# A change to a kernel

A Trainium2 kernel in Tile. Each change is traced through the code before it is run; then its result is given, and at the end why.

## The inputs

From the reference program:

~~~python
D_MODEL = 2048
BATCH = 1
SEQ = 256
DEPTH = 2
N_MIXERS = 2
N_MLA_LAYERS = (DEPTH + 1) // 2
N_SSM_LAYERS = DEPTH // 2
D_FF = 4 * D_MODEL
RMS_EPS = 1e-6
MLA_HEADS = 16
QK_NOPE_DIM = 128
QK_ROPE_DIM = 64
QK_HEAD_DIM = QK_NOPE_DIM + QK_ROPE_DIM
V_HEAD_DIM = 128
Q_LORA_RANK = 512
KV_LORA_RANK = 512
MLA_IN_DIM = Q_LORA_RANK + KV_LORA_RANK + QK_ROPE_DIM
ROPE_THETA = 10000.0
Q_BLOCK = 128
SSM_EXPAND = 2
SSM_D_INNER = SSM_EXPAND * D_MODEL
SSM_HEAD_DIM = 64
SSM_HEADS = SSM_D_INNER // SSM_HEAD_DIM
SSM_GROUPS = 8
SSM_HEADS_PER_GROUP = SSM_HEADS // SSM_GROUPS
SSM_STATE = 128
SSM_CONV_WIDTH = 4
SSM_CHUNK = 256
SSM_CONV_DIM = SSM_D_INNER + 2 * SSM_GROUPS * SSM_STATE
SSM_IN_DIM = SSM_D_INNER + SSM_CONV_DIM + SSM_HEADS
kernel_name = "hybrid_mla_mamba2_sqrelu_trunk"
~~~

The reference program's inputs, by name, type and shape:

~~~text
x: float32 [1, 256, 2048]
positions: int32 [1, 256]
mix_norm_g: float32 [2, 2048]
mlp_norm_g: float32 [2, 2048]
mlp_w_in: float32 [2, 2048, 8192]
mlp_w_out: float32 [2, 8192, 2048]
mla_w_in: float32 [1, 2048, 1088]
mla_q_norm_g: float32 [1, 512]
mla_w_uq: float32 [1, 512, 3072]
mla_kv_norm_g: float32 [1, 512]
mla_w_ukv: float32 [1, 512, 4096]
mla_qk_norm_q: float32 [1, 192]
mla_qk_norm_k: float32 [1, 192]
mla_w_o: float32 [1, 2048, 2048]
ssm_w_in: float32 [1, 2048, 10304]
ssm_conv_w: float32 [1, 4, 6144]
ssm_conv_b: float32 [1, 6144]
ssm_dt_bias: float32 [1, 64]
ssm_a_log: float32 [1, 64]
ssm_d: float32 [1, 64]
ssm_norm_g: float32 [1, 4096]
ssm_w_out: float32 [1, 4096, 2048]
~~~

## The kernel

This version passes the check below. Parts that the changes do not touch are left out, as marked.

~~~python
import math
from contextlib import ExitStack
import numpy as np
import concourse.bacc as bacc
import concourse.bass as bass
import concourse.tile as tile
from concourse import bass_utils, mybir
F32 = mybir.dt.float32
F32R = mybir.dt.float32r
I32 = mybir.dt.int32
AF = mybir.ActivationFunctionType
ALU = mybir.AluOpType
AX = mybir.AxisListType
PSUM = bass.MemoryType.PSUM
# ... lines 15 to 40 left out
class Unit:
    def __init__(self, key, nk, n, loads, make):
        self.key, self.nk, self.n, self.loads, self.make = key, nk, n, loads, make
class Load:
    def __init__(self, pool, src):
        self.pool, self.src, self.tile = pool, src, None
class Flow:
    def __init__(self, nc, pools, seq, ahead):
        self.nc, self.pools, self.ahead = nc, pools, ahead
        self.units = [u for entry in seq for u in entry(self)]
        self.loaded, self.done, self.at = 0, 0, 0
        self.split = {}
    def fetch(self, ld, cuts=None, beside=None):
        n = ld.src.shape[-1]
        ld.tile = self.pools[ld.pool].tile([P, 1024], F32, tag=ld.pool, name=f"w{ld.pool}{self.loaded}")
# ... lines 56 to 59 left out
    def load(self, upto, cuts=None, beside=None):
        while self.loaded < min(upto, len(self.units)):
# ... lines 62 to 64 left out
    def halves(self, raw, n, step=None):
        nc = self.nc
        h = self.pools["wh"].tile([P, 1024], F32R, tag="wh", name=f"wh{self.done}")
        lo = self.pools["wl"].tile([P, 1024], F32R, tag="wl", name=f"wl{self.done}")
# ... lines 69 to 73 left out
    def narrow_halves(self, raw):
        nc = self.nc
        out = []
        for q, p in enumerate(("wh", "wl")):
            t = self.pools[p].tile([P, 1024], F32R, tag=p, name=f"{p}{self.done}")
            v = t.rearrange("p (k r n) -> p k r n", r=2, n=64)
            w = raw.rearrange("p (k n) -> p k n", n=64)[:, 8 * q:8 * q + 8]
            nc.scalar.activation(v[:, :, 0], w, AF.Copy)
            nc.vector.tensor_tensor(v[:, :, 1], w, v[:, :, 0].bitcast(F32), ALU.subtract)
            out.append(t)
        return out
    def convert(self, upto):
        while self.done < min(upto, len(self.units)):
            self.load(self.done + 1)
            self.split[self.done] = self.units[self.done].make()
            self.done += 1
    def next(self, key):
        j, u = self.at, self.units[self.at]
        assert u.key == key, (u.key, key)
        self.load(j + 1 + self.ahead[0])
        self.convert(j + 1 + self.ahead[1])
        self.at += 1
        return u, self.split.pop(j)
    def more(self, key):
        return self.at < len(self.units) and self.units[self.at].key == key
    def piece(self, key):
        while True:
            u, (h, lo) = self.next(key)
            n = u.nk * u.n
            end = not self.more(key)
            yield (u.nk, h[:, :n].rearrange("p (k n) -> p k n", k=u.nk),
                   lo[:, :n].rearrange("p (k n) -> p k n", k=u.nk), end)
            if end:
                return
def classical(key, src, nk=4, n=512):
    def units(flow):
        out = []
        if n == 64:
            ld = Load("raw", src)
            return [Unit(key, nk, n, [ld], lambda: flow.narrow_halves(ld.tile))]
        for k in range(0, nk, 2):
            ld = Load("raw", src[:, k * n:(k + 2) * n])
            first = key == ("ain", "c", 0)
            out.append(Unit(key, 2, n, [ld], lambda ld=ld, f=first: flow.halves(ld.tile, 2 * n, 512 if f else None)))
        return out
    return units
def part(key, src):
    def units(flow):
        ld = Load("raw", src)
        return [Unit(key, 2, 512, [ld], lambda: flow.halves(ld.tile, 1024))]
    return units
def seven(layer, p, src):
    state = {}
    def quarter(d, i, j):
        return src[2 * i + d // 2, 2 * p + j][:, (d % 2) * 1024:(d % 2) * 1024 + 1024]
    def unit(flow, name, d):
        nc = flow.nc
        st = state.setdefault(d, {})
        add = lambda out, a, b: nc.vector.tensor_tensor(st[out].tile, st[a].tile, st[b].tile, ALU.add)
        halves = lambda q: flow.halves(st[q].tile, 1024)
        def make():
            if name == "N7":
                add("b22", "b12", "b22")
                out = halves("b22")
                if d in LATE5:
                    nc.gpsimd.dma_start(st["b12"].tile, quarter(d, 0, 0), accum_op=ALU.add)
                return out
            if name == "N5" and d not in LATE5:
                add("b12", "b11", "b12")
                return halves("b12")
            if name == "N6":
                add("b11", "b11", "b22")
                out = halves("b11")
                nc.gpsimd.dma_start(st["b11"].tile, quarter(d, 1, 0), accum_op=ALU.add)
                return out
            return halves({"M1": "b11", "N4": "b11", "N5": "b12"}.get(name, name))
        def load(k, pool, q):
            st[k] = Load(pool, quarter(d, *q))
            return st[k]
        loads = {"M1": lambda: [load("b11", "rx", (0, 0))],
                 "N7": lambda: [load("b12", B12, (0, 1)), load("b22", "raw", (1, 1))],
# ... lines 155 to 160 stand in the diff
        nc = self.nc
        pool = lambda name, bufs, **kw: ctx.enter_context(tc.tile_pool(name=name, bufs=bufs, **kw))
        self.c = pool("const", 1)
        self.st = pool("stat", 24)
        self.res = pool("res", 1)
        self.xtp = pool("xt", 8)
        self.k4 = pool("k4", 8)
        self.s2 = pool("s2", 8)
        self.gb = pool("gb", 2)
        self.wp = {"raw": pool("raw", 6), "wh": pool("wh", 4), "wl": pool("wl", 4)}
        self.queue, self.pump = [], None
        self.nsm = 0
        self.uid = 0
    def name(self, s):
        self.uid += 1
        return f"{s}_{self.uid}"
    def banks(self, ctx, *sizes):
        pools = [ctx.enter_context(self.tc.tile_pool(name=name, bufs=n, space=PSUM, reuse_waits="tile"))
                 for name, n in zip(("acc", "sm", "yp"), sizes)]
        self.acc, self.sm, self.yp = pools + pools[-1:] * (3 - len(pools))
    def ps(self, pool, name):
        return pool.tile([P, 512], F32, tag=pool.name, name=self.name(name))
    def later(self, n, fn):
        self.queue.append([n, fn])
    def tick(self):
        ready = []
        for e in self.queue:
            e[0] -= 1
        ready = [e for e in self.queue if e[0] < 0]
        self.queue = [e for e in self.queue if e[0] >= 0]
        for e in ready:
            e[1]()
        if self.pump:
            self.pump()
    def drain(self):
        while self.queue:
            self.tick()
    def stat(self, n):
        return self.st.tile([P, 16], F32, tag="st", name=self.name("st"))[:, :n]
    def scratch(self):
        return self.s2.tile([P, 512], F32, tag="s2", name=self.name("s2"))
    def acc_tile(self):
        return self.ps(self.acc, "acc")
    def bank(self, wide=True):
        if wide == "acc":
            return self.acc_tile()
        self.nsm += 1
        if wide and self.nsm % 2:
            return self.ps(self.yp, "yp")
        return self.ps(self.sm, "sm")
    def ktile(self, pool, dt=F32R):
        return pool.tile([P, 4, 256], dt, tag=pool.name, name=self.name(pool.name))
    def rsqrt(self, ssq, n, width, eps=EPS, scale=None):
        nc = self.nc
        r = self.stat(n)
        if width:
            ssq, v = self.stat(n), ssq
            nc.gpsimd.tensor_scalar(ssq, v, 1.0 / width, eps, ALU.mult, ALU.add)
        nc.gpsimd.tensor_tensor(r, ssq, self.mhalf[:, :n], ALU.pow)
        return r
    def square_sum(self, src, acc, scale=1.0):
        n = src.shape[-1]
        junk = self.scratch()
        self.nc.scalar.activation(junk[:, :n], src, AF.Square, scale=scale, accum_out=acc)
    def split_out(self, h, lo, src):
        self.nc.scalar.activation(h, src, AF.Copy)
        self.nc.vector.tensor_tensor(lo, src, h.bitcast(F32), ALU.subtract)
    def transposes(self, src, h, lo, t, wide=True):
        sl = slice(t * P, (t + 1) * P)
        self.transposed(src, h[:, :, sl], lo[:, :, sl], wide)
    def transposed(self, src, h, lo, wide=True):
        b = self.bank(wide)
        for j in range(4):
            self.nc.tensor.transpose(b[:, j * P:(j + 1) * P], src[:, j * P:(j + 1) * P], self.ident)
        self.split_out(h, lo, b.rearrange("p (k n) -> p k n", k=4))
    def block(self, keys, lhs, n=512, accs=None, first=True, last=True, mid=()):
        nc = self.nc
        if accs is None:
# ... lines 239 to 268 left out
    def narrow_block(self, key, tiles, then, lag=1):
        nc = self.nc
        w = [t.rearrange("p (k n) -> p k n", n=P) for t in self.flow.next(key)[1]]
        acc = self.bank(False)
        for kt in range(16):
            for i in range(2):
                nc.tensor.matmul(acc[:, :256], w[kt // 8][:, kt % 8], tiles[kt // 4][i][:, kt % 4],
                                 start=kt == 0 and i == 0, stop=kt == 15 and i == 1)
        s = self.scratch()
        nc.vector.tensor_copy(s[:, :256], acc[:, :256])
        def fold():
            b = self.bank(False)
# ... lines 281 to 286 left out
    def from_tiles(self, tiles, off=0):
# ... lines 288 to 298 left out
        t = self.gb.tile([P, 512], F32, tag="gb", name=self.name("gb"))
# ... lines 300 to 324 left out
    def set_rstd(self, ssq):
# ... lines 326 to 328 left out
        keep = self.rs_pool[self.phase % 2]
        self.phase += 1
        self.nc.gpsimd.tensor_copy(keep[:, 0:2], r)
        self.nc.gpsimd.tensor_scalar(keep[:, 2:4], r, 0.5, None, ALU.mult)
        self.rs = [keep[:, t:t + 1] for t in range(2)]
        self.rsh = [keep[:, 2 + t:3 + t] for t in range(2)]
# ... lines 335 to 338 left out
    def start(self, seq):
# ... lines 340 to 347 left out
        bank = self.ps(self.sm, "warmed")
        for _ in range(WARM):
            nc.tensor.matmul(bank, warm[:, :P], warm, start=True, stop=True)
# ... lines 351 to 395 left out
        for n, at in enumerate(X_AT):
            self.later(at, lambda n=n: stats(n))
    def mlp(self, layer, gain):
        with ExitStack() as ctx:
            self.banks(ctx, 4, 2, 2)
            mp = ctx.enter_context(self.tc.tile_pool(name="mlp", bufs=1, reuse_waits="tile"))
            for name, n in (("rx", 4), ("ry", 1)):
                self.flow.pools[name] = ctx.enter_context(self.tc.tile_pool(name=name, bufs=n, reuse_waits="tile"))
            self.flow.ahead = (4, 3)
            self.mlp_body(mp, layer, gain)
    def combinations(self, mp, xa):
        nc = self.nc
        f, S = {}, {}
        def whole(i, t):
            pool = "rx" if len(f) < 3 else "ry"
            f[i, t] = self.flow.pools[pool].tile([P, 1024], F32, tag=pool, name=self.name("xf"))
# ... lines 412 to 422 left out
        def one():
# ... lines 424 to 426 left out
            put("N5", a22, mp)
            f["s1"] = a22
        def two():
            put("N7", less(f[0, 1], f[0, 1], f[0, 0]), mp)
            put("N6", less(f[0, 0], f[0, 0], f["s1"]), mp)
# ... lines 432 to 436 left out
    def mlp_body(self, mp, layer, gain):
# ... lines 438 to 454 left out
        S, steps = self.combinations(mp, xa)
        S["M1"], S["N4"], S["M2"] = xa[0, 0], xa[1, 1], xa[1, 0]
        out, bank, v, count = {}, {}, {}, {}
        due = []
        at = [0.0, 0.0]
# ... lines 460 to 477 left out
        def after(name, p):
            if name == "M1":
                v["m1"] = self.scratch()
                nc.scalar.activation(v["m1"], bank["M1"], AF.Copy)
            elif name in ("N5", "N6"):
# ... lines 483 to 486 left out
                sub(w, bank["N6"], v["m1"])
                plus(c, bank["N5"], w)
                plus(w, bank["N7"], w)
                plus(e, bank["N7"], c)
                v["w"], v["c"] = w, c
                turn(relu_in_place(e, 1), p, 1, 1, TR[0])
            elif name == "N4":
                sub(v["w"], bank["N4"], v["w"])
                turn(relu_in_place(v["w"], 1), p, 0, 1, TR[1])
            elif name == "M2":
                plus(v["m1"], bank["M2"], v["m1"])
                turn(relu_in_place(v["m1"], 0), p, 0, 0, TR[2])
            elif name == "N3":
                plus(v["c"], bank["N3"], v["c"])
# ... lines 501 to 505 left out
        for tok in tokens:
            key = (tok[0], layer) + tok[1:]
            if tok[0] == "s":
# ... lines 509 to 512 left out
                if count.setdefault(name, 0) % 4 == 0:
                    pool = self.sm if name == "N7" else self.acc
                    bank[name] = pool.tile([P, 512], F32, tag=pool.name, name=self.name("st"))
                count[name] += 1
                self.products([bank[name]], key, lambda k, t: [x[:, k] for x in S[name]], d,
# ... lines 518 to 521 left out
            elif tok[0] == "c":
                _, p, j, o = tok
                if o == 0:
                    out["c"] = pair_of_banks(self.yp if j else self.acc)
# ... lines 526 to 534 left out
            else:
                _, p, nb, o = tok
                if o == 0:
                    out[nb] = pair_of_banks(self.yp)
# ... lines 539 to 551 left out
            accs = self.block(keys, lhs_u(7))
            if gain is not None:
                self.finalize(nb, accs)
            else:
                for t in range(2):
                    self.result(t, nb, slice(0, 512), accs[t])
        if gain is not None:
            self.boundary_end()
    def result(self, t, nb, cols, acc):
        x = self.x[t][nb][:, cols]
        self.nc.vector.tensor_tensor(x, acc[:, cols], x, ALU.add)
        self.nc.sync.dma_start(self.out[t * P:(t + 1) * P, nb * 512 + cols.start:nb * 512 + cols.stop], x)
    def last_block(self, keys, lhs):
        units = [(wh, wl) for key in keys for nk, wh, wl, end in self.flow.piece(key)]
        for t, cols in ((0, slice(0, 512)), (1, slice(0, 256)), (1, slice(256, 512))):
            acc = self.acc_tile()
            for i, (wh, wl) in enumerate(units):
                for q in range(2):
                    ah, al = lhs(2 * i + q, t)
                    for a, w in ((ah, wh), (al, wh), (ah, wl)):
                        self.nc.tensor.matmul(acc[:, cols], a, w[:, q, cols], start=i + q == 0 and w is wh and a is ah,
                                              stop=i == len(units) - 1 and q == 1 and w is wl)
            self.result(t, 3, cols, acc)
    def rope_tables(self, mp):
        nc = self.nc
        self.cc = mp.tile([P, 4, 64], F32, name="cc")
        self.ss = mp.tile([P, 4, 64], F32, name="ss")
        posf = self.stat(2)
        nc.vector.tensor_copy(posf, self.pos)
        ang = mp.tile([P, 2, 2, 32], F32, name="ang")
        inv = self.cst[:, C_INV:C_INV + 32]
        raw = mp.tile([P, 2, 32], F32, name="angr")
        for t in range(2):
            nc.vector.tensor_scalar(raw[:, t], inv, posf[:, t:t + 1], None, ALU.mult)
        hi = mp.tile([P, 2, 32], F32R, name="angh")
        nc.vector.tensor_copy(hi, raw)
        nc.vector.tensor_copy(ang[:, 0], hi.bitcast(F32))
        nc.vector.tensor_tensor(ang[:, 1], raw, hi.bitcast(F32), ALU.subtract)
        a2 = ang.rearrange("p a t f -> p (a t f)")
        tot = mp.tile([P, 128], F32, name="angs")
        pr = mp.tile([P, 128], F32, name="angp")
        rd = mp.tile([P, 128], F32, name="angq")
        def fraction(v, c=MAGIC):
            nc.vector.tensor_scalar(rd, v, c, c, ALU.add, ALU.subtract)
            nc.vector.tensor_tensor(v, v, rd, ALU.subtract)
        parts = inv_two_pi_parts()
        nc.vector.tensor_scalar(tot, a2, parts[4], None, ALU.mult)
        nc.vector.tensor_scalar(pr, a2, parts[3], None, ALU.mult)
        nc.vector.tensor_tensor(tot, tot, pr, ALU.add)
        for i in (2, 1, 0):
            nc.vector.tensor_scalar(pr, a2, parts[i], None, ALU.mult)
            if i == 0:
                fraction(pr, 2 * MAGIC)
            fraction(pr)
            nc.vector.tensor_tensor(tot, tot, pr, ALU.add)
        fraction(tot)
        f = tot[:, 0:64]
        nc.vector.tensor_tensor(f, tot[:, 0:64], tot[:, 64:128], ALU.add)
        nc.vector.tensor_scalar(rd[:, 0:64], f, MAGIC, MAGIC, ALU.add, ALU.subtract)
        nc.vector.tensor_tensor(f, f, rd[:, 0:64], ALU.subtract)
        nc.vector.tensor_scalar(f, f, 0.4999999, -0.4999999, ALU.min, ALU.max)
        self.later(3, lambda: self.rope_trig(mp, f, pr))
    def rope_trig(self, mp, f, pr):
        nc = self.nc
        sn = pr[:, 0:64]
        cs = pr[:, 64:128]
        with self.tc.issue_after(self.flow.last.ins):
            nc.scalar.activation(sn, f, AF.Sin, scale=2 * math.pi)
            nc.scalar.activation(cs, f, AF.Sin, scale=math.pi)
        nc.vector.tensor_tensor(cs, cs, cs, ALU.mult)
        nc.vector.tensor_scalar(cs, cs, -2.0, 1.0, ALU.mult, ALU.add)
        sn3 = sn.rearrange("p (t f) -> p t f", t=2)
        cs3 = cs.rearrange("p (t f) -> p t f", t=2)
        for h in range(2):
            cv = self.cc.rearrange("p (t h) f -> p t h f", t=2)[:, :, h, :]
            sv = self.ss.rearrange("p (t h) f -> p t h f", t=2)[:, :, h, :]
            nc.gpsimd.tensor_copy(cv[:, :, 0:32], cs3)
# ... lines 629 to 635 stand in the diff
        a = mp.tile([P, 4, 64], F32, tag="ropea", name=self.name("ra"), bufs=1).rearrange("p (t h) f -> p t h f", t=2)[:, :, 0:m]
        b = mp.tile([P, 4, 64], F32, tag="ropeb", name=self.name("rb"), bufs=1).rearrange("p (t h) f -> p t h f", t=2)[:, :, 0:m]
        nc.gpsimd.tensor_tensor(a, x, cc, ALU.mult)
        nc.gpsimd.tensor_tensor(b[:, :, :, 0:32], x[:, :, :, 32:64], ss[:, :, :, 0:32], ALU.mult)
        nc.gpsimd.tensor_tensor(b[:, :, :, 32:64], x[:, :, :, 0:32], ss[:, :, :, 32:64], ALU.mult)
        nc.gpsimd.tensor_tensor(x, a, b, ALU.add)
    def latent(self, accs, gain, tiles):
        nc = self.nc
        ssq = self.stat(2)
        for t in range(2):
            self.square_sum(accs[t], ssq[:, t:t + 1], scale=self.rs[t])
        r = self.rsqrt(ssq, 2, 512)
        r2 = self.stat(2)
        nc.vector.tensor_tensor(r2, r, self.rs_pool[(self.phase - 1) % 2][:, 0:2], ALU.mult)
        g = self.gain_tile(gain)
        fns = []
        for t in range(2):
            cn = self.scratch()
            nc.vector.scalar_tensor_tensor(cn, accs[t], r2[:, t:t + 1], g, ALU.mult, ALU.mult)
            fns.append(lambda t=t, cn=cn: self.transposes(cn, tiles[0], tiles[1], t))
        return fns
    def mla(self, gain):
        nc, d = self.nc, self.d
        with ExitStack() as ctx:
            mp = ctx.enter_context(self.tc.tile_pool(name="mla", bufs=1, reuse_waits="tile"))
            self.mla_body(mp, gain)
    def mla_body(self, mp, gain):
        nc, d = self.nc, self.d
        cq = [mp.tile([P, 4, 256], F32R, name=f"cq{i}") for i in range(2)]
        ckv = [mp.tile([P, 4, 256], F32R, name=f"ckv{i}") for i in range(2)]
        mask = mp.tile([P, 384], F32, name="mask")
        def setup():
            nc.gpsimd.memset(mask[:, P:256], 0.0)
            for o in (0, 256):
                nc.scalar.activation(mask[:, o:o + P], self.cst[:, C_MQ:C_MQ + P], AF.Copy)
            self.rope_tables(mp)
        self.later(2, setup)
        xT = self.from_tiles(self.xT)
        accs = self.block([("ain", "c", q) for q in range(4)], xT)
        for fn in self.latent(accs, d["kvg"], ckv):
            self.later(3, fn)
        accs = self.block([("ain", "q", q) for q in range(4)], xT)
        lat = self.latent(accs, d["qg"], cq)
        kro = mp.tile([P, 2, 64], F32, name="kro")
        krss = mp.tile([P, 4], F32, name="krss")
        kraw = mp.tile([P, 2, 64], F32, name="kraw")
        def k_rope(b):
            for t in range(2):
                nc.vector.tensor_scalar(kraw[:, t], b[:, t * 64:(t + 1) * 64], self.rs[t], None, ALU.mult)
                for h in range(2):
                    self.square_sum(kraw[:, t], krss[:, 2 * t + h:2 * t + h + 1], scale=HD ** -0.5)
                nc.vector.tensor_tensor(kro[:, t], kraw[:, t], self.cst[:, C_GK + 128:C_GK + 192], ALU.mult)
            nc.vector.tensor_scalar(krss, krss, EPS, None, ALU.add)
        self.narrow_block(("ain", "r", 0), self.xT, k_rope)
        gq = self.cst[:, C_GQ:C_GQ + HD]
        gk = self.cst[:, C_GK:C_GK + HD]
        cqT, ckvT = self.from_tiles([cq]), self.from_tiles([ckv])
        oT = [(self.ktile(self.k4), self.ktile(self.k4)) for _ in range(4)]
        U = [dict() for _ in range(UNITS)]
        def s0q(u):
            U[u]["q"] = self.block([("uq", u)], cqT, n=384)
        def q_stats(u):
            accs = U[u]["q"]
            ssq = self.stat(4)
            for t in range(2):
                for h in range(2):
                    self.square_sum(accs[t][:, h * HD:(h + 1) * HD], ssq[:, 2 * t + h:2 * t + h + 1])
            U[u]["qr"] = self.rsqrt(ssq, 4, HD)
        def q_norm(u):
            accs, r = U[u]["q"], U[u]["qr"]
            qn = mp.tile([P, 2, 2 * HD], F32, tag="qn", name=f"qn{u}", bufs=2)
            for turned in (True, False):
                for t in range(2):
                    for h in range(2):
                        o, i, n = (256 + h * 64, P, 64) if turned else (h * P, 0, P)
                        nc.vector.scalar_tensor_tensor(qn[:, t, o:o + n], accs[t][:, h * HD + i:h * HD + i + n],
                                                       r[:, 2 * t + h:2 * t + h + 1], gq[:, i:i + n], ALU.mult, ALU.mult)
                if turned:
                    self.rope(mp, qn[:, :, 256:384].rearrange("p t (h f) -> p t h f", h=2))
            U[u]["qn"] = qn
        def s0kv(u, mid=()):
            accs = self.block([("ukv", u)], ckvT, mid=mid)
            v = mp.tile([P, 2, 2, P], F32, tag="v", name=f"v{u}", bufs=3)
# ... lines 719 to 726 left out
        def k_norm(u):
            accs, r = U[u]["kv"], U[u]["kr"]
            kn = mp.tile([P, 2, 2 * HD], F32, tag="kn", name=f"kn{u}", bufs=2)
# ... lines 730 to 736 left out
        def s1(u, name):
            src = U[u][name + "n"]
            dst = self.ktile(self.xtp, F32)
            for i in range(2):
                b = self.bank()
# ... lines 742 to 747 left out
                v = b[:, :parts * 256].rearrange("p (k n) -> p k n", k=parts)
                if (i == 0) == (name == "q"):
                    nc.vector.tensor_copy(dst[:, 2 * i:2 * i + parts], v)
                else:
                    nc.scalar.activation(dst[:, 2 * i:2 * i + parts], v, AF.Copy)
            U[u][name + "T"] = dst
        def s2(u):
            qT, kT = U[u]["qT"], U[u]["kT"]
            p = self.ktile(self.xtp, F32).rearrange("p a b -> p (a b)")
            mx, nm, sm, rc = self.stat(4), self.stat(4), self.stat(4), self.stat(4)
            spans = ((0, P), (P, 384))
            parts = ((0, P), (P, 256))
            bs = [self.bank() for h in range(2)]
            for h in range(2):
                for o, n in parts:
                    nc.tensor.matmul(bs[h][:, o:o + n], qT[:, h, o:o + P], kT[:, h, :n], start=o == 0, stop=False,
                                     skip_group_check=o > 0)
            for o, n in parts:
                for h in range(2):
                    r = slice(64 * h, 64 * h + 64)
                    nc.tensor.matmul(bs[h][:, o:o + n], qT[r, 2, o:o + P], kT[r, 2, :n], start=False, stop=True,
                                     skip_group_check=o > 0)
            for h in range(2):
                b = bs[h]
                for i, (a, z) in enumerate(spans):
                    j = 2 * h + i
                    nc.vector.tensor_tensor_reduce(p[:, h * 384 + a:h * 384 + z], b[:, a:z], mask[:, a:z], 1.0, LEAST,
                                                   ALU.add, ALU.max, mx[:, j:j + 1])
                U[u]["nm"] = nc.vector.tensor_scalar(nm[:, 2 * h:2 * h + 2], mx[:, 2 * h:2 * h + 2], -SCALE, None, ALU.mult)
                for i, (a, z) in enumerate(spans):
                    j = 2 * h + i
                    v = p[:, h * 384 + a:h * 384 + z]
                    nc.scalar.activation(v, v, AF.Exp, bias=nm[:, j:j + 1], scale=SCALE, accum_out=sm[:, j:j + 1])
                nc.vector.reciprocal(rc[:, 2 * h:2 * h + 2], sm[:, 2 * h:2 * h + 2])
                for i, (a, z) in enumerate(spans):
                    j = 2 * h + i
                    nc.vector.tensor_scalar(p[:, h * 384 + a:h * 384 + z], p[:, h * 384 + a:h * 384 + z], rc[:, j:j + 1],
                                            None, ALU.mult)
            U[u]["p"] = p
        def s3(u):
            p = U[u]["p"]
            pT = self.ktile(self.xtp, F32).rearrange("p a b -> p (a b)")
            for h in range(2):
                b = self.bank()
                for i in range(3):
                    nc.tensor.transpose(b[:, i * P:(i + 1) * P], p[:, h * 384 + i * P:h * 384 + (i + 1) * P], self.ident)
                if h == 0:
                    nc.vector.tensor_copy(pT[:, 0:384], b[:, 0:384])
                else:
                    nc.scalar.activation(pT[:, 384:768], b[:, 0:384], AF.Copy)
            U[u]["pT"] = pT
        def s4(u):
            pT, v = U[u]["pT"], U[u]["v"]
            b = self.bank()
            for h in range(2):
                o = h * 256
                nc.tensor.matmul(b[:, o:o + 256], v[:, 0, h], pT[:, h * 384:h * 384 + 256], start=True, stop=False)
                nc.tensor.matmul(b[:, o + P:o + 256], v[:, 1, h], pT[:, h * 384 + 256:h * 384 + 384], start=False, stop=True)
            h, lo = oT[u // 2]
            k = (u % 2) * 2
            self.split_out(h[:, k:k + 2], lo[:, k:k + 2], b.rearrange("p (k n) -> p k n", k=2))
            U[u].clear()
        lhs = self.from_tiles(oT)
        wo = lambda nb, qs: [("wo", q, nb) for q in qs]
        def wob(nb, q, accs=None):
            return self.block(wo(nb, [q]), self.from_tiles(oT, 4 * q), accs=accs, first=q == 0, last=q == 3)
        s0kv(0, lat)
        self.rope(mp, kro.unsqueeze(2))
        s0q(0)
        q_stats(0)
        k_norm(0)
        s0q(1)
        q_norm(0)
        q_stats(1)
        s0kv(1)
        q_norm(1)
        k_norm(1)
        a0 = a1 = None
# ... lines 826 to 831 stand in the diff
            elif u == UNITS - 2:
                a0 = wob(0, 0)
            else:
                wob(0, 2, a0)
            if u:
                s4(u - 1)
            s2(u)
            if u + 2 < UNITS:
                with self.tc.issue_after(U[u]["nm"].ins):
                    q_norm(u + 2)
                s0kv(u + 2)
            elif u == UNITS - 2:
                wob(0, 1, a0)
            else:
                self.boundary_begin(gain, True)
                a1 = wob(1, 0)
            s3(u)
            if u + 2 < UNITS:
                k_norm(u + 2)
        wob(1, 1, a1)
        s4(UNITS - 1)
        wob(1, 2, a1)
        wob(0, 3, a0)
        self.finalize(0, a0)
        wob(1, 3, a1)
        self.finalize(1, a1)
        for nb in (2, 3):
            self.finalize(nb, self.block(wo(nb, range(4)), lhs))
        self.boundary_end()
    def ssm(self, gain):
        with ExitStack() as ctx:
            self.banks(ctx, 4, 4)
            sp = ctx.enter_context(self.tc.tile_pool(name="ssm", bufs=1, reuse_waits="tile"))
            dp = ctx.enter_context(self.tc.tile_pool(name="cum", bufs=1, space=bass.MemoryType.DRAM))
            self.ssm_body(sp, dp, gain)
    def ssm_body(self, sp, dp, gain):
        nc, d, cst = self.nc, self.d, self.cst
        lhs_x = self.from_tiles(self.xT)
        xT, rs = self.xT, self.rs
        dt = sp.tile([P, 2, 64], F32, name="dt")
        cumT = sp.tile([P, 2, 64], F32, name="cumT")
        edge = sp.tile([P, 2, 64], F32, name="edge")
        cumD = dp.tile([32, 2 * S], F32, name="cumD")
        cb, fm, xg, xd, yT, ws = {}, {}, {}, {}, {}, {}
        ready, gated = set(), set()
        cm, decayed, brought, asked, last, turn_of = {}, {}, {}, set(), [-99.0], [0]
        at, due = [0.0, 0.0], []
        count = [0]
        def when(us, fn):
            count[0] += 1
            due.append((at[0] + us, count[0], fn))
        def small(us, fn, gap=2.6):
            at[1] = max(at[0] + us, at[1] + gap)
            when(at[1] - at[0], fn)
        def move(us):
            at[0] += us
            while due and min(due)[0] <= at[0]:
                e = min(due)
                due.remove(e)
                e[2]()
        heads_of = lambda v: v.rearrange("p (h f) -> p h f", h=8)
        spread = lambda v, g: v[:, 8 * g:8 * g + 8].unsqueeze(2).to_broadcast([P, 8, 64])
        diagonal = lambda: cst[:, C_TRI:C_TRI + P]
        def evac(accs):
            ev = []
            for t in range(2):
                e = self.scratch()
                nc.scalar.activation(e, accs[t], AF.Copy, scale=rs[t])
                ev.append(e)
            return ev
        def conv(ev, ct, dst, after, lag=8):
            def half(j):
                b = self.ps(self.sm, "sm")
                for k in range(2):
                    for t in range(2):
                        o = k * 256 + t * P
                        nc.tensor.transpose(b[:, o:o + P], ev[t][:, (2 * j + k) * P:(2 * j + k + 1) * P], self.ident)
                at[0] += 0.45
                a = self.scratch()
                for k in range(2):
                    c = ct + 2 * j + k
                    wc = lambda i: cst[:, C_CW + 4 * c + i:C_CW + 4 * c + i + 1]
                    v, o = b[:, k * 256:(k + 1) * 256], a[:, k * 256:(k + 1) * 256]
                    nc.scalar.activation(o, v, AF.Identity, bias=cst[:, C_CB + c:C_CB + c + 1], scale=wc(3))
                    for i in (2, 1, 0):
                        m = 3 - i
                        nc.vector.scalar_tensor_tensor(o[:, m:256], v[:, 0:256 - m], wc(i), o[:, m:256], ALU.mult, ALU.add)
                nc.scalar.activation(dst(j, a), a, AF.Silu)
                if j:
                    after()
            small(lag, lambda: half(0))
            small(lag, lambda: half(1), 4.0)
        def bc_done(name, i, accs):
            t = self.ktile(self.k4, F32)
            fm[name, i] = t
            def after():
                if ("B", i) in fm and ("C", i) in fm and name == "C":
                    for g in range(4 * i, 4 * i + 4):
                        small(7, lambda g=g: cb_group(g))
            conv(evac(accs), (32 if name == "B" else 40) + 4 * i,
                 lambda j, a: t[:, 2 * j:2 * j + 2].rearrange("p a b -> p (a b)"), after, 8)
        def cb_group(g):
            B, C = fm["B", g // 4][:, g % 4], fm["C", g // 4][:, g % 4]
            b = self.ps(self.sm, "sm")
            nc.tensor.matmul(b[:, 0:256], B[:, 0:P], C, start=True, stop=True)
            nc.tensor.matmul(b[:, 256:384], B[:, P:256], C[:, P:256], start=True, stop=True)
            at[0] += 0.65
# ... lines 939 to 944 left out
        def dt_products():
            w = [t.rearrange("p (k n) -> p k n", n=P) for t in self.flow.next(("si", "dt", 0, 0))[1]]
            acc = self.ps(self.sm, "sm")
            for kt in range(16):
                for i in range(2):
                    nc.tensor.matmul(acc[:, :256], w[kt // 8][:, kt % 8], xT[kt // 4][i][:, kt % 4],
                                     start=kt == 0 and i == 0, stop=kt == 15 and i == 1)
            v = self.scratch()
            nc.vector.tensor_copy(v[:, :256], acc[:, :256])
            def fold():
                b = self.ps(self.sm, "sm")
# ... lines 956 to 960 left out
        def dt_chain(b):
# ... lines 962 to 986 left out
            keep = self.scratch()
            cum = keep[:64, 0:256]
            def cums():
                b = self.ps(self.sm, "sm")
# ... lines 991 to 997 left out
            def back():
                b = self.ps(self.sm, "sm")
# ... lines 1000 to 1012 left out
        def x_done(g, accs):
# ... lines 1014 to 1019 left out
            def back(t):
                b = self.ps(self.sm, "sm")
# ... lines 1022 to 1025 left out
                x = sp.tile([P, 512], F32, tag="xtm", name=f"xtm{g}_{t}", bufs=XTM)
                nc.scalar.activation(x, b, AF.Copy)
                w = sp.tile([P, 512], F32, tag="xd", name=f"xd{g}_{t}", bufs=XD)
# ... lines 1029 to 1038 left out
            def across(xw):
                b = self.ps(self.sm, "sm")
# ... lines 1041 to 1049 left out
        def decay_begin(g):
            if g >= GROUPS:
                return
            cm[g] = sp.tile([P, 8, 2, P], F32, tag="cm", name=f"cm{g}", bufs=2)
# ... lines 1054 to 1081 left out
        def product(g):
            y = [self.ps(self.yp, "y") for t in range(2)]
# ... lines 1084 to 1104 left out
        def gate(g):
# ... lines 1106 to 1117 left out
            def turn(t):
                sl = slice(t * P, (t + 1) * P)
                b = self.ps(self.sm, "sm")
# ... lines 1121 to 1153 left out
        while due:
# ... lines 1155 to 1191 left out
def merged(p, blocks):
# ... lines 1193 to 1208 left out
        return True
    while main or late or second or units:
        op = next((q for q in (late, main, second) if q and ready(*q[0])), None)
        filler = t >= rest and len(units) > (4 if p == 7 and op else 0)
        if filler and (op is None or work > t * ve / pe - 2):
            b, o = units.pop(0)
            out.append(b + (o,))
            t, work = t + 2.72, work + 1.22
            if not units or units[0][0] != b:
                rest, work = t + (PAUSE if b[0] == "o" else 10), work + 1.37
        else:
            if op is None:
                op = late or second
            n, d = op.pop(0)
            out.append(("s", p, n, d))
            t, work = t + 1.36, work + (1.22 if n == "N5" and d in LATE5 else vector.get(n, 2.44))
            done[n, d] = t
            if n in ("N5", "N6") and d == 3 and {("N5", 3), ("N6", 3)} <= set(done):
                work += 2.73
            elif d == 3 and n in ("N4", "M2", "N3"):
                work += 0.68
    return out
def plan():
    out = [("c", 0, 0, o) for o in range(8)]
    for p in range(1, 8):
        first = [(("o", p - 2, 3), 4)] if p > 1 else [(("c", 0, 1), 8)]
        out += merged(p, first + [(("o", p - 1, nb), 4) for nb in range(4 if p == 7 else 3)])
    return out
def sequence(d):
    seq = []
    add = lambda *a: seq.append(classical(*a))
    for j, name in ((1, "c"), (0, "q")):
        for q in range(4):
            add(("ain", name, q), d["ain"][q, j])
    add(("ain", "r", 0), d["ainr"], 16, 64)
    uq = lambda u: add(("uq", u), d["uq"][u], 4, 384)
    ukv = lambda u: add(("ukv", u), d["ukv"][u])
    wo = lambda nb, qs: [add(("wo", q, nb), d["wo"][q, nb]) for q in qs]
    ukv(0)
    uq(0), uq(1)
    ukv(1)
    for u in range(2, UNITS):
        uq(u)
        ukv(u)
    wo(0, (0, 1, 2)), wo(1, (0, 1, 2))
    wo(0, (3,)), wo(1, (3,))
    wo(2, range(4)), wo(3, range(4))
    def mlp(i):
        mi, mo = d[f"mi{i}"], d[f"mo{i}"]
        unit = [seven(i, p, mi) for p in range(8)]
        for tok in plan():
            if tok[0] == "s":
                seq.append(lambda flow, t=tok: [unit[t[1]](flow, *t[2:])])
            else:
                kind, p, j, o = tok
                src = mi[o // 2, 2 * p + j] if kind == "c" else mo[2 * p + o // 2, j]
                seq.append(part((kind, i) + tok[1:], src[:, (o % 2) * 1024:(o % 2) * 1024 + 1024]))
        for nb in range(4):
            for q in range(2):
                add(("mo", i, 7, nb, q), mo[14 + q, nb])
    mlp(0)
    col = lambda name, i: {"z": 0, "x": 8, "B": 16, "C": 18}[name] + i
    so = lambda k, nb: add(("so", k, nb), d["so"][k, nb])
    for tok in ssm_plan():
        if tok[0] == "dt":
            add(("si", "dt", 0, 0), d["sidt"], 16, 64)
        else:
            kind, name, i, o = tok
            src = d["so"][2 * name + o // 2, i] if kind == "o" else d["si"][o // 2, col(name, i)]
            seq.append(part((("so",) if kind == "o" else ("si",)) + (name, i, o), src[:, (o % 2) * 1024:(o % 2) * 1024 + 1024]))
    for pair in ((0, 1), (2, 3)):
        for k in (6, 7):
            for nb in pair:
                so(k, nb)
    mlp(1)
    return seq
def trunk(tc, d, out):
    with ExitStack() as ctx:
# ... lines 1287 to 1293 stand in the diff
        k.ssm(d["g"][2])
        k.mlp(1, None)
        k.drain()
def pieces(w, n=512):
    K, N = w.shape
    return np.ascontiguousarray(w.reshape(K // 512, 4, P, N // n, n).transpose(0, 3, 2, 1, 4)).reshape(K // 512, N // n, P, 4 * n)
def narrow(w):
    return np.ascontiguousarray(w.reshape(16, P, 64).transpose(1, 0, 2)).reshape(P, 1024)
def rows(v, n):
    return np.ascontiguousarray(np.broadcast_to(v.reshape(-1, 1, n), (v.size // n, P, n)))
def kernel(x, positions, mix_norm_g, mlp_norm_g, mlp_w_in, mlp_w_out,
           mla_w_in, mla_q_norm_g, mla_w_uq, mla_kv_norm_g, mla_w_ukv,
           mla_qk_norm_q, mla_qk_norm_k, mla_w_o,
           ssm_w_in, ssm_conv_w, ssm_conv_b, ssm_dt_bias, ssm_a_log, ssm_d,
           ssm_norm_g, ssm_w_out):
    f = lambda a: np.asarray(a)
    x = f(x).reshape(S, D)
    a = {}
    a["x"] = np.ascontiguousarray(x)
    a["xT"] = np.ascontiguousarray(x.T.reshape(4, 4, P, S).transpose(0, 2, 1, 3))
    a["pos"] = np.ascontiguousarray(f(positions).reshape(2, P).T)
    mi, wi = f(mla_w_in)[0], f(ssm_w_in)[0]
    a["ain"] = pieces(mi[:, :1024])
    a["ainr"] = narrow(mi[:, 1024:])
    a["uq"] = pieces(f(mla_w_uq)[0], 384)[0]
    kv = f(mla_w_ukv)[0].reshape(512, UNITS, 2, 2, P).transpose(0, 1, 3, 2, 4).reshape(512, 4096)
    a["ukv"] = pieces(kv)[0]
    a["wo"] = pieces(f(mla_w_o)[0])
    for i in range(2):
        a[f"mi{i}"] = pieces(f(mlp_w_in)[i])
        a[f"mo{i}"] = pieces(f(mlp_w_out)[i])
    a["si"] = pieces(wi[:, :10240])
    a["sidt"] = narrow(wi[:, 10240:])
    a["so"] = pieces(f(ssm_w_out)[0])
    a["g"] = np.stack([rows(f(mlp_norm_g)[0], 512), rows(f(mix_norm_g)[1], 512), rows(f(mlp_norm_g)[1], 512)])
    a["qg"] = rows(f(mla_q_norm_g)[0], 512)[0]
    a["kvg"] = rows(f(mla_kv_norm_g)[0], 512)[0]
    a["sng"] = rows(f(ssm_norm_g)[0], 512)
    one = np.ones((P, P), np.float32)
    upper = np.triu(one, 1)
    sel = np.concatenate([np.eye(64, dtype=np.float32)] * 2, 0)
    inv = (10000.0 ** (-np.arange(0, 64, 2, dtype=np.float64) / 64)).astype(np.float32)
    rep = lambda v: np.broadcast_to(f(v).reshape(1, -1), (P, f(v).size))
    cw = f(ssm_conv_w)[0].reshape(4, 48, P).transpose(2, 1, 0).reshape(P, 192)
    a["cst"] = np.ascontiguousarray(np.concatenate([
        np.eye(P, dtype=np.float32), f(mix_norm_g)[0].reshape(16, P).T, rep(f(mla_qk_norm_q)[0]), rep(f(mla_qk_norm_k)[0]),
        upper * np.float32(NEG), np.triu(one), sel, rep(inv), rep(f(ssm_dt_bias)[0]),
        rep(f(ssm_a_log)[0]), cw, f(ssm_conv_b)[0].reshape(48, P).T, rep(f(ssm_d)[0])], axis=1, dtype=np.float32))
    assert a["cst"].shape[1] == C_END
    nc = bacc.Bacc("TRN2", target_bir_lowering=False, num_devices=1, dynamic_dma_scratch_size=4096)
    d = {k: nc.dram_tensor(k, v.shape, I32 if k == "pos" else F32, kind="ExternalInput").ap() for k, v in a.items()}
    out = nc.dram_tensor("out", (S, D), F32, kind="ExternalOutput").ap()
    with tile.TileContext(nc) as tc:
        trunk(tc, d, out)
    res = bass_utils.run_bass_kernel_spmd(nc, [a], core_ids=[0])
    return res.results[0]["out"].reshape(1, S, D)
~~~

## The check

Each version is built for the chip and then run in the instruction-level simulator with its race detector on. The run must end, and the outputs must be finite and agree with the reference within bounds. A version can fail by a data race, a semaphore race, a deadlock, NaN or inf, wrong values, a read of memory that it has not written, or a refusal by the build. The simulator fills memory that was never written with NaN and refuses most reads of bytes that still belong to an earlier tile. Tile gives a tile its slot at its first write; tiles of one tag take their slots in the order in which the code first writes them, while other ready work may be reordered; a deadlock over slots is found when the kernel is built.

## Change 1, to the kernel above

~~~diff
--- before.py
+++ after.py
@@ -155,6 +155,13 @@
                  "M2": lambda: [load("M2", "raw", (1, 0))], "N3": lambda: [load("N3", "raw", (1, 1))]}
         return Unit(("s", layer, p, name, d), 2, 512, loads.get(name, list)(), make)
     return unit
+class Ring:
+    name = "bank"
+    def __init__(self, pools):
+        self.pools, self.n = pools, 0
+    def tile(self, *a, **kw):
+        self.n += 1
+        return self.pools[(self.n - 1) % len(self.pools)].tile(*a, **kw)
 class Trunk:
     def __init__(self, tc, ctx, d, out):
         self.tc, self.nc, self.d, self.out = tc, tc.nc, d, out
@@ -629,7 +636,7 @@
             nc.gpsimd.tensor_copy(cv[:, :, 32:64], cs3)
             nc.gpsimd.tensor_copy(sv[:, :, 32:64], sn3)
             nc.gpsimd.tensor_scalar(sv[:, :, 0:32], sn3, -1.0, None, ALU.mult)
-    def rope(self, mp, x, eng=None):
+    def rope(self, mp, x):
         nc = self.nc
         m = x.shape[2]
         cc, ss = (v.rearrange("p (t h) f -> p t h f", t=2)[:, :, 0:m] for v in (self.cc, self.ss))
@@ -826,6 +833,8 @@
         for u in range(UNITS):
             s1(u, "q")
             s1(u, "k")
+            if u == 0:
+                self.acc.n += 4
             if u + 2 < UNITS:
                 s0q(u + 2)
                 q_stats(u + 2)
@@ -1287,7 +1296,8 @@
         ctx.enter_context(tc.manual_schedule(engines={mybir.EngineType.PE}))
         k = Trunk(tc, ctx, d, out)
         with ExitStack() as front:
-            k.banks(front, 8)
+            ring = Ring([front.enter_context(tc.tile_pool(name=f"bank{i}", bufs=1, space=PSUM, reuse_waits="tile")) for i in range(8)])
+            k.acc = k.sm = k.yp = ring
             k.start(sequence(d))
             k.mla(d["g"][0])
         k.mlp(0, d["g"][1])
~~~

### Trace

1. Hunks in order.
 - Hunk 1 adds class `Ring`: a counter `n` and a list of pools. Its `tile` hands call number i to pool (i-1) % 8.
 - Hunk 2 drops the parameter `eng=None` from `rope`. No buffer is touched.
 - Hunk 3 adds `self.acc.n += 4` after the two `s1` calls of u = 0. It moves the ring's phase by four PSUM banks.
 - Hunk 4 replaces `k.banks(front, 8)` (one pool, 8 slots) with eight PSUM pools `bank0` to `bank7` of `bufs=1`. It sets `k.acc = k.sm = k.yp = ring`.

2. Names and space. `ps` calls `pool.tile([P, 512], F32, tag=pool.name, name=...)`. `Ring.name` is "bank", so every pool sees the one tag "bank" and the call passes through `*a, **kw`. Each tile is 512 × 4 = 2048 bytes, one bank. Eight pools of one bank make 16 KiB per partition, which is all of PSUM, as the Trainium skill's PSUM page gives it (8 banks of 2 KiB). The old pool of eight slots took the same. `self.acc.n` exists during `mla`, since `acc` is the Ring. `mlp` and `ssm` call `self.banks` and overwrite `acc`, `sm` and `yp`, and `front` has closed by then. No space or name fault here.

3. `rope` without `eng`. The printed calls are `self.rope(mp, qn[...])` and `self.rope(mp, kro.unsqueeze(2))`, neither of which passes a third argument. The body uses `nc.gpsimd` throughout, on SBUF tiles. The left-out part of `k_norm` may call it too; that cannot be seen. The printed calls fit the new signature.

4. What changes in slot choice. Before, a tile could take any of eight slots that was free at its first write. Now tile number i is bound to bank (i-1) % 8, and with `bufs=1` it must wait until the previous tile of that bank is released. A release depends on all accessors of that tile, including those written later in the code. So the question is whether any tile is still to be accessed by later code when the ring comes round to its bank.

5. Front part, first trips. `self.block` with `accs` None yields two accumulators (`accs[0]`, `accs[1]` are used); the allocation line itself is left out, but the callers index two.
 - In the opening, `s0kv(0, lat)` takes 2, the two transposes in `lat` take one each, `s0q(0)` takes 2 and `s0q(1)` takes 2: eight by these calls.
 - If no other tile falls among them, `s0kv(1)` then lands on the banks of kv0. The readers of kv0, in `s0kv(0)` and in `k_norm(0)`, stand before `s0q(1)` and `s0kv(1)` in the code.
 - q0, read by `q_norm(0)`, is likewise finished before its banks come round.
 
 These are only waits on evacuation, and none points forward.

6. A middle trip, u = 3. The order is `s1` q (2), `s1` k (2), `s0q(5)` (2), `s4(2)` (1), `s2(3)` (2), `s0kv(5)` (2), `s3(3)` (2): 13 tiles. Accumulators of `s0q(5)` at ring places r, r+1 are last read in `q_norm(5)`, which follows `s2(3)`; that is three tiles later, fewer than six. Those of `s0kv(5)` are read by `k_norm(5)`, two tiles later. Each other tile is evacuated inside its own function. The middle of the loop is sound.

7. The added `+= 4` at u = 0. It skips four banks once. Skipped banks are merely not reallocated then, so their old tiles stay valid and the next holder waits as usual. It changes only the phase; it does not change how many tiles are taken between any two later points. It cannot by itself expose an unwritten bank.

8. The last trips. `UNITS` is 8: 16 heads, two per unit, and `ukv` is reshaped with `UNITS, 2, 2, P` to 4096 columns. At u = 6 the branch is `a0 = wob(0, 0)`. `wob` calls `self.block(..., accs=accs, first=q == 0, last=q == 3)`, so the same two tiles are accumulated into by `wob(0, 1, a0)`, `wob(0, 2, a0)` and `wob(0, 3, a0)`, then read by `self.finalize(0, a0)`. Let `a0` have banks p and p+1. What is taken next, in order:
 - `s4(5)`: `b = self.bank()`, bank p+2.
 - `s2(6)`: `bs = [self.bank() for h in range(2)]`, p+3 and p+4.
 - `wob(0, 1, a0)`: none.
 - `s3(6)`: one per h, p+5 and p+6.
 - u = 7, `s1(7, "q")`: one per i, p+7 and then p+8, which is p modulo 8.
 
 `bank()` chooses between `yp` and `sm`, but all three names are the one ring, so the choice does not alter the count.

9. Is bank p free by then? The second transpose group of `s1(7, "q")` needs `a0[0]` released. That release needs `wob(0, 2, a0)`, `wob(0, 3, a0)` and `finalize(0, a0)`, all later in the code. TensorE has `manual_schedule`, so the transposes stand ahead of those matmuls on its queue. Might a different order help? No: `wob(0, 3, a0)` takes `self.from_tiles(oT, 12)`, the tiles of `oT[3]`. `s4(7)` writes part of these through `oT[u // 2]`, and it reads `U[7]["pT"]`, which comes from `s3(7)`, `s2(7)` and so from `U[7]["qT"]`, the product of that same `s1(7, "q")`. This is a cycle through data as well as through queue order.

10. Can unseen lines break the count? Tiles taken by queued closures or by the left-out body of `boundary_begin` could only add calls to the ring. From `a0` to `finalize(0, a0)` the printed code takes 1 + 2 + 2 + 4 + 1 + 2 + 2 + 2 + 1 = 17 tiles beyond `a0`, more than two full turns, and each full turn meets p and p+1. The phase of step 7 drops out, since both ends shift alike. The only printed skip lies at u = 0, long before.

11. `a1`, briefly. It is taken at u = 7 by `wob(1, 0)`, after which come `s3(7)` (2), `s4(7)` (1) and then the pairs for nb 2 and 3 after `finalize(1, a1)`. Only three printed tiles follow before its end, so `a1` would not collide.

12. Weighing. Space, tags, names and the middle of the loop hold. The long-lived pair `a0` does not fit a strict rotation of eight: `s1(7, "q")` waits for a bank whose release needs the result of `s1(7, "q")`. This holds on every schedule, and a wait on slots is found when the kernel is built, before any simulated read could go wrong. A stale read or race is not expected first, because Tile makes the new tile wait for the release. The forecast is a deadlock over slots.

Verdict before the run: it deadlocks (chance of passing: 5 in 100).

### Result

The version deadlocked.

~~~text
DeadlockException: Deadlock detected!
Tile gb_392_2842 (needed by I-2843, InstDMACopy from kernel.py::307) is waiting for a slot of tag 'gb' of pool 'gb' (bufs=2); all of that tag's slots are held by gb_372_2604, gb_383_2670.
Tile wh57_2385 (needed by I-2387, InstActivation from kernel.py::71) is waiting for a slot of tag 'wh' of pool 'wh' (bufs=4); all of that tag's slots are held by wh53_2242, wh54_2298, wh55_2316, wh56_2367.
Tile sm_353_2350 (needed by I-2351, InstMatmult from kernel.py::754) is waiting for a slot of tag 'bank' of pool 'bank0' (bufs=1); all of that tag's slots are held by acc_338_2220.
Tile wraw63_2489 (needed by I-2490, InstDMACopy from kernel.py::59) is waiting for a slot of tag 'raw' of pool 'raw' (bufs=6); all of that tag's slots are held by wraw57_2296, wraw58_2314, wraw59_2365, wraw60_2383, wraw61_2442, wraw62_2460.
If the tiles on a line above must be live at the same time, raise bufs= for their tag or give some of them another tag.
  line 1356, in kernel: with tile.TileContext(nc) as tc:
~~~

## Trying a fix

Step 9 found it: sm_353 is the second tile of s1(7, "q"), and acc_338 in bank0 is a0[0], the tile that step 8 counted. A repair must keep rotation off accumulators still awaiting matmuls; holding a1 likewise protects its later additions from left-out closures.

~~~diff
--- before.py
+++ after.py
@@ -159,6 +159,14 @@
     name = "bank"
     def __init__(self, pools):
-        self.pools, self.n = pools, 0
+        self.pools, self.n, self.held = pools, 0, set()
+    def pair(self, make):
+        out = []
+        for _ in range(2):
+            out.append(make())
+            self.held.add((self.n - 1) % len(self.pools))
+        return out
     def tile(self, *a, **kw):
+        while self.n % len(self.pools) in self.held:
+            self.n += 1
         self.n += 1
         return self.pools[(self.n - 1) % len(self.pools)].tile(*a, **kw)
@@ -840,5 +848,6 @@
                 q_stats(u + 2)
             elif u == UNITS - 2:
-                a0 = wob(0, 0)
+                a0 = self.acc.pair(self.acc_tile)
+                wob(0, 0, a0)
             else:
                 wob(0, 2, a0)
@@ -854,5 +863,6 @@
             else:
                 self.boundary_begin(gain, True)
-                a1 = wob(1, 0)
+                a1 = self.acc.pair(self.acc_tile)
+                wob(1, 0, a1)
             s3(u)
             if u + 2 < UNITS:
@@ -865,4 +875,5 @@
         wob(1, 3, a1)
         self.finalize(1, a1)
+        self.acc.held.clear()
         for nb in (2, 3):
             self.finalize(nb, self.block(wo(nb, range(4)), lhs))
~~~

With a0 in bank0 and bank1, the six others rotate and sm_353 moves to bank2. From a1 on, four banks serve s3(7), s4(7) and any closures, whose tiles should be evacuated promptly. The hold ends after finalize(1, a1), so the last blocks have all eight banks. PSUM use stays at eight banks. The risk is in left-out lines: block must accept a preallocated pair on its first piece, and closures inside the last blocks must not go round to live accumulators. Chance of passing: 83 in 100.

The patched version passed the check.

The run confirms that keeping `a0`'s banks out of the rotation lets the build finish and the check pass; the patched version was not run on a chip. The patch cures the fault and keeps the ring. It gives up the full rotation of eight, down to six and then four banks. The hold on `a1` guards against guessed, left-out closures and was never tested alone. The hold on `a0` outlasts the call `finalize(0, a0)`. Whether it also outlasts the last read of `a0` is not shown, since the body of `finalize` is left out.

## Why change 1 failed

A strict rotation of `bufs=1` pools makes each tile wait for one particular bank, even when another is free. Such a wait must never depend on work that itself needs the waiting tile. The rule comes from `Ring.tile` and the build's message.

Before the change, eight slots under one tag protected these lines: any free slot served, so two held by `a0` left six for the short-lived tiles. The `gb`, `wh` and `raw` lines of the message are likely knock-on waits.

On a chip. The build stops while the instructions are being ordered, so no program exists and nothing reaches a chip.

The trace in hindsight. Step 8 decided it, by counting to p+8, and step 9 closed the cycle through `oT[3]`. The recounts of steps 6, 10 and 11 hold on the printed calls.

Step 5 rested on left-out allocation lines in `block`, and on the tile that `fold` in `narrow_block` takes not falling among its eight, which the printed lines do not show. Step 9 rested on the unseen body of `from_tiles`, and step 10 left unseen tiles open. The message settles the stretch that matters: its two names span 16, the two of `a0` and 14 made by printed calls, so no other name was made between them.

What `boundary_begin` or `finalize` may take was not reached by the reported wait. The patched version holds the banks of `a1` as well, so its pass does not test step 11, in which `a1` has no hold.

To carry over. When one tag with several slots becomes a strict rotation of `bufs=1` pools, count the tiles taken between the first write and the last access of each long-lived tile. If the rotation returns to its bank while that tile's remaining work depends on the new tile, through data or through the order of a queue, the build deadlocks.
